# Start-up phase: the low split of the first weight quarter moved to GpSimd, and the TensorE warm-up matmuls reshaped

A Trainium2 kernel in raw Bass, reviewed for correctness before it was run.

## The reference

~~~python
import jax, jax.numpy as jnp
from jax import lax
import numpy as np
D_MODEL = 1024
BATCH = 1
SEQ = 256
DEPTH = 2
N_HEADS = 8
N_KV_HEADS = 2
HEAD_DIM = 64
ATTN_WIDTH = N_HEADS * HEAD_DIM
KV_WIDTH = N_KV_HEADS * HEAD_DIM
WINDOW = 128
ROT_DIM = HEAD_DIM // 4
ROPE_THETA = 500000.0
HGRN_HEADS = 4
HGRN_HEAD_DIM = 128
HGRN_WIDTH = HGRN_HEADS * HGRN_HEAD_DIM
CHUNK = 64
NORM_EPS = 1e-6
MASK_VALUE = -1e30
SPLITS = (ATTN_WIDTH, KV_WIDTH, KV_WIDTH, ATTN_WIDTH,
          HGRN_WIDTH, HGRN_WIDTH, HGRN_WIDTH, HGRN_WIDTH,
          D_MODEL, D_MODEL)
IN_WIDTH = 2 * ATTN_WIDTH + 2 * KV_WIDTH + 4 * HGRN_WIDTH + 2 * D_MODEL
def rms_norm(x, w):
    xf = x.astype(jnp.float32)
    y = xf * lax.rsqrt(jnp.mean(xf * xf, axis=-1, keepdims=True) + NORM_EPS)
    return (y * w.astype(jnp.float32)).astype(x.dtype)
def partial_rope(x, positions):
    half = ROT_DIM // 2
    inv_freq = jnp.power(ROPE_THETA, -jnp.arange(half, dtype=jnp.float32) * (2.0 / ROT_DIM))
    ang = positions.astype(jnp.float32)[..., None] * inv_freq
    cos = jnp.cos(ang)[:, :, None, :]
    sin = jnp.sin(ang)[:, :, None, :]
    xr = x[..., :ROT_DIM].astype(jnp.float32)
    x1, x2 = xr[..., :half], xr[..., half:]
    rot = jnp.concatenate([x1 * cos - x2 * sin, x2 * cos + x1 * sin], axis=-1)
    return jnp.concatenate([rot.astype(x.dtype), x[..., ROT_DIM:]], axis=-1)
def sliding_window_attention(q, k, v, sinks):
    B, T = q.shape[0], q.shape[1]
    nb = T // WINDOW
    G = N_HEADS // N_KV_HEADS
    qb = q.astype(jnp.float32).reshape(B, nb, WINDOW, N_KV_HEADS, G, HEAD_DIM) * (HEAD_DIM ** -0.5)
    def band(a):
        a = a.astype(jnp.float32).reshape(B, nb, WINDOW, N_KV_HEADS, HEAD_DIM)
        prev = jnp.pad(a[:, :-1], ((0, 0), (1, 0), (0, 0), (0, 0), (0, 0)))
        return jnp.concatenate([prev, a], axis=2)
    kb, vb = band(k), band(v)
    blk = jnp.arange(nb)[:, None]
    qpos = blk * WINDOW + jnp.arange(WINDOW)[None, :]
    kpos = (blk - 1) * WINDOW + jnp.arange(2 * WINDOW)[None, :]
    delta = qpos[:, :, None] - kpos[:, None, :]
    mask = (delta >= 0) & (delta < WINDOW) & (kpos[:, None, :] >= 0)
    s = jnp.einsum('bnqhgd,bnkhd->bhgnqk', qb, kb)
    s = jnp.where(mask, s, MASK_VALUE)
    sink = sinks.astype(jnp.float32).reshape(N_KV_HEADS, G)[None, :, :, None, None, None]
    m = jnp.maximum(jnp.max(s, axis=-1, keepdims=True), sink)
    p = jnp.exp(s - m)
    p = p / (jnp.sum(p, axis=-1, keepdims=True) + jnp.exp(sink - m))
    o = jnp.einsum('bhgnqk,bnkhd->bnqhgd', p, vb)
    return o.reshape(B, T, ATTN_WIDTH)
def hgrn2_recurrence(q, k, v, logf):
    B, T, H, Dk = q.shape
    Dv = v.shape[-1]
    n = T // CHUNK
    def chunks(a):
        return a.reshape(B, n, CHUNK, H, a.shape[-1]).transpose(1, 0, 3, 2, 4)
    causal = jnp.tril(jnp.ones((CHUNK, CHUNK), dtype=bool))[:, :, None]
    def step(S, blk):
        qc, kc, vc, gc = blk
        G = jnp.cumsum(gc, axis=-2)
        diff = G[:, :, :, None, :] - G[:, :, None, :, :]
        decay = jnp.exp(jnp.where(causal, diff, MASK_VALUE))
        scores = jnp.einsum('bhtd,bhsd,bhtsd->bhts', qc, kc, decay)
        o = (jnp.einsum('bhts,bhsv->bhtv', scores, vc)
             + jnp.einsum('bhtd,bhdv->bhtv', qc * jnp.exp(G), S))
        G_end = G[:, :, -1:, :]
        S = (S * jnp.exp(G_end)[:, :, 0, :, None]
             + jnp.einsum('bhsd,bhsv->bhdv', kc * jnp.exp(G_end - G), vc))
        return S, o
    S0 = jnp.zeros((B, H, Dk, Dv), jnp.float32)
    _, o = lax.scan(step, S0, (chunks(q), chunks(k), chunks(v), chunks(logf)))
    return o.transpose(1, 0, 3, 2, 4).reshape(B, T, H, Dv)
def first_inputs(seed: int = 0) -> dict:
    key = jax.random.key(seed)
    ks = jax.random.split(key, 12)
    f32 = jnp.float32
    x = jax.random.normal(ks[0], (BATCH, SEQ, D_MODEL), f32)
    offsets = jax.random.randint(ks[1], (BATCH, 1), 0, 1024, dtype=jnp.int32)
    positions = (jnp.arange(SEQ, dtype=jnp.int32)[None, :] + offsets).astype(jnp.int32)
    norm_w = 1.0 + 0.02 * jax.random.normal(ks[2], (DEPTH, D_MODEL), f32)
    w_in = jax.random.normal(ks[3], (DEPTH, D_MODEL, IN_WIDTH), f32) * D_MODEL ** -0.5
    attn_sinks = 0.5 * jax.random.normal(ks[4], (DEPTH, N_HEADS), f32)
    hgrn_norm_w = 1.0 + 0.02 * jax.random.normal(ks[5], (DEPTH, HGRN_HEAD_DIM), f32)
    w_up_attn = jax.random.normal(ks[6], (DEPTH, ATTN_WIDTH, D_MODEL), f32) * ATTN_WIDTH ** -0.5
    w_up_hgrn = jax.random.normal(ks[7], (DEPTH, HGRN_WIDTH, D_MODEL), f32) * HGRN_WIDTH ** -0.5
    w_out = jax.random.normal(ks[8], (DEPTH, D_MODEL, D_MODEL), f32) * D_MODEL ** -0.5
    lb_logits = 0.1 * jax.random.normal(ks[9], (DEPTH, HGRN_WIDTH), f32)
    final_norm_w = 1.0 + 0.02 * jax.random.normal(ks[10], (D_MODEL,), f32)
    return {'x': x, 'positions': positions, 'norm_w': norm_w, 'w_in': w_in,
            'attn_sinks': attn_sinks, 'hgrn_norm_w': hgrn_norm_w, 'w_up_attn': w_up_attn,
            'w_up_hgrn': w_up_hgrn, 'w_out': w_out, 'lb_logits': lb_logits,
            'final_norm_w': final_norm_w}
def first_block(x, positions, norm_w, w_in, attn_sinks, hgrn_norm_w, w_up_attn, w_up_hgrn,
              w_out, lb_logits, final_norm_w):
    B, T, _ = x.shape
    split_points = [int(s) for s in np.cumsum(SPLITS)[:-1]]
    lb_soft = jax.nn.softmax(lb_logits.astype(jnp.float32), axis=0)
    lb_all = jnp.cumsum(lb_soft, axis=0) - lb_soft[0]
    for layer in range(DEPTH):
        h = rms_norm(x, norm_w[layer])
        proj = h @ w_in[layer]
        (q, k, v, z_attn, q_h, f_h, i_h, g_h, gate_attn, gate_hgrn) = jnp.split(proj, split_points, axis=-1)
        q = partial_rope(q.reshape(B, T, N_HEADS, HEAD_DIM), positions)
        k = partial_rope(k.reshape(B, T, N_KV_HEADS, HEAD_DIM), positions)
        v = v.reshape(B, T, N_KV_HEADS, HEAD_DIM)
        a = sliding_window_attention(q, k, v, attn_sinks[layer]).astype(x.dtype) * jax.nn.silu(z_attn)
        lb = lb_all[layer]
        fx = f_h.astype(jnp.float32)
        logf = jnp.log(lb + (1.0 - lb) * jax.nn.sigmoid(fx))
        kin = (1.0 - lb) * jax.nn.sigmoid(-fx)
        qin = jax.nn.silu(q_h.astype(jnp.float32))
        heads = lambda t: t.reshape(B, T, HGRN_HEADS, HGRN_HEAD_DIM)
        o = hgrn2_recurrence(heads(qin), heads(kin), heads(i_h.astype(jnp.float32)), heads(logf))
        o = o * lax.rsqrt(jnp.mean(o * o, axis=-1, keepdims=True) + NORM_EPS) * hgrn_norm_w[layer].astype(jnp.float32)
        b = o.reshape(B, T, HGRN_WIDTH).astype(x.dtype) * jax.nn.silu(g_h)
        merged = (jax.nn.sigmoid(gate_attn) * (a @ w_up_attn[layer])
                  + jax.nn.sigmoid(gate_hgrn) * (b @ w_up_hgrn[layer]))
        x = x + merged @ w_out[layer]
    return rms_norm(x, final_norm_w)
DEPTH_2 = 1
N_ATT_HEADS = 8
ATT_WIDTH = N_ATT_HEADS * HEAD_DIM
Q_BLOCK = 128
CONV_WIDTH = 512
CONV_K = 3
N_GROUPS = 4
EXPERTS_PER_GROUP = 4
N_EXPERTS = N_GROUPS * EXPERTS_PER_GROUP
TOP_K_IN_GROUP = 2
D_EXPERT = 256
PLE_DIM = 256
EPS = 1e-6
NEG_INF = -1e30
PROJ_SIZES = (ATT_WIDTH, ATT_WIDTH, ATT_WIDTH, N_ATT_HEADS,
              CONV_WIDTH, CONV_WIDTH, CONV_WIDTH, D_MODEL, D_MODEL)
PROJ_WIDTH = 3 * ATT_WIDTH + N_ATT_HEADS + 3 * CONV_WIDTH + 2 * D_MODEL
def rms_norm_2(x, g):
    xf = x.astype(jnp.float32)
    y = xf * lax.rsqrt(jnp.mean(xf * xf, axis=-1, keepdims=True) + EPS)
    return (y * g.astype(jnp.float32)).astype(x.dtype)
def split_offsets():
    offs, acc = [], 0
    for s in PROJ_SIZES[:-1]:
        acc += s
        offs.append(acc)
    return offs
def forgetting_attention(q, k, v, log_f):
    b, s, h, d = q.shape
    n_blocks = s // Q_BLOCK
    c = jnp.cumsum(log_f, axis=1).transpose(0, 2, 1)
    qh = q.transpose(0, 2, 1, 3)
    kh = k.transpose(0, 2, 1, 3)
    vh = v.transpose(0, 2, 1, 3)
    q_blocks = jnp.moveaxis(qh.reshape(b, h, n_blocks, Q_BLOCK, d), 2, 0)
    c_blocks = jnp.moveaxis(c.reshape(b, h, n_blocks, Q_BLOCK), 2, 0)
    key_pos = jnp.arange(s)
    scale = HEAD_DIM ** -0.5
    def one_block(args):
        qb, cqb, blk = args
        q_pos = blk * Q_BLOCK + jnp.arange(Q_BLOCK)
        logits = jnp.einsum('bhqd,bhkd->bhqk', qb, kh).astype(jnp.float32) * scale
        logits = logits + (cqb[..., :, None] - c[..., None, :])
        causal = key_pos[None, :] <= q_pos[:, None]
        logits = jnp.where(causal, logits, NEG_INF)
        probs = jax.nn.softmax(logits, axis=-1)
        return jnp.einsum('bhqk,bhkd->bhqd', probs.astype(vh.dtype), vh)
    out = lax.map(one_block, (q_blocks, c_blocks, jnp.arange(n_blocks)))
    out = out.transpose(1, 0, 3, 2, 4).reshape(b, s, h * d)
    return out
def causal_short_conv(u, w):
    s = u.shape[1]
    u_pad = jnp.pad(u, ((0, 0), (CONV_K - 1, 0), (0, 0)))
    y = w[0] * u_pad[:, 0:s]
    for j in range(1, CONV_K):
        y = y + w[j] * u_pad[:, j:j + s]
    return y
def hierarchical_moe(h, w_rg, b_rg, w_re, b_re, w_gate, w_up, w_down):
    b, s, d = h.shape
    ht = h.reshape(b * s, d)
    g_logits = (ht @ w_rg + b_rg).astype(jnp.float32)
    g_prob = jax.nn.softmax(g_logits, axis=-1)
    g_val, g_idx = lax.top_k(g_prob, 1)
    e_logits = (ht @ w_re + b_re).astype(jnp.float32)
    e_logits = e_logits.reshape(-1, N_GROUPS, EXPERTS_PER_GROUP)
    e_in = jnp.take_along_axis(e_logits, g_idx[:, :, None], axis=1)[:, 0]
    e_prob = jax.nn.softmax(e_in, axis=-1)
    e_val, e_idx = lax.top_k(e_prob, TOP_K_IN_GROUP)
    e_val = e_val / jnp.sum(e_val, axis=-1, keepdims=True)
    gate = g_val * e_val
    global_idx = g_idx * EXPERTS_PER_GROUP + e_idx
    combine = jnp.sum(jax.nn.one_hot(global_idx, N_EXPERTS, dtype=jnp.float32)
                      * gate[..., None], axis=1)
    a = jnp.einsum('td,edf->tef', ht, w_gate)
    u = jnp.einsum('td,edf->tef', ht, w_up)
    hid = jax.nn.silu(a) * u * combine[..., None].astype(ht.dtype)
    out = jnp.einsum('tef,efd->td', hid, w_down)
    return out.reshape(b, s, d)
def second_inputs(seed: int = 0) -> dict:
    key = jax.random.key(seed)
    ks = jax.random.split(key, 24)
    L, D = DEPTH_2, D_MODEL
    f32 = jnp.float32
    def nrm(k, shape, scale):
        return jax.random.normal(k, shape, f32) * scale
    def gain(k, shape):
        return 1.0 + 0.05 * jax.random.normal(k, shape, f32)
    return {
        "x": nrm(ks[0], (BATCH, SEQ, D), 1.0),
        "p": nrm(ks[1], (DEPTH_2, BATCH, SEQ, PLE_DIM), 1.0),
        "attn_norm_g": gain(ks[2], (L, D)),
        "w_in": nrm(ks[3], (L, D, PROJ_WIDTH), D ** -0.5),
        "b_f": 1.0 + 3.0 * jax.random.uniform(ks[4], (L, N_ATT_HEADS), f32),
        "q_norm_g": gain(ks[5], (L, HEAD_DIM)),
        "k_norm_g": gain(ks[6], (L, HEAD_DIM)),
        "conv_w": nrm(ks[7], (L, CONV_K, CONV_WIDTH), CONV_K ** -0.5),
        "w_out_att": nrm(ks[8], (L, ATT_WIDTH, D), ATT_WIDTH ** -0.5),
        "w_out_conv": nrm(ks[9], (L, CONV_WIDTH, D), CONV_WIDTH ** -0.5),
        "w_o": nrm(ks[10], (L, D, D), D ** -0.5),
        "ffn_norm_g": gain(ks[11], (L, D)),
        "w_rg": nrm(ks[12], (L, D, N_GROUPS), D ** -0.5),
        "b_rg": nrm(ks[13], (L, N_GROUPS), 0.01),
        "w_re": nrm(ks[14], (L, D, N_EXPERTS), D ** -0.5),
        "b_re": nrm(ks[15], (L, N_EXPERTS), 0.01),
        "w_gate": nrm(ks[16], (L, N_EXPERTS, D, D_EXPERT), D ** -0.5),
        "w_up": nrm(ks[17], (L, N_EXPERTS, D, D_EXPERT), D ** -0.5),
        "w_down": nrm(ks[18], (L, N_EXPERTS, D_EXPERT, D), D_EXPERT ** -0.5),
        "ple_norm_g": gain(ks[19], (L, D)),
        "w_pg": nrm(ks[20], (L, D, D), D ** -0.5),
        "w_ple": nrm(ks[21], (L, PLE_DIM, D), PLE_DIM ** -0.5),
    }
def second_block(x, p, attn_norm_g, w_in, b_f, q_norm_g, k_norm_g, conv_w, w_out_att,
              w_out_conv, w_o, ffn_norm_g, w_rg, b_rg, w_re, b_re, w_gate, w_up, w_down,
              ple_norm_g, w_pg, w_ple):
    b, s, _ = x.shape
    offs = split_offsets()
    for i in range(DEPTH_2):
        h = rms_norm_2(x, attn_norm_g[i])
        proj = h @ w_in[i]
        q, k, v, f_logit, cb, cc, cu, ga, gb = jnp.split(proj, offs, axis=-1)
        q = rms_norm_2(q.reshape(b, s, N_ATT_HEADS, HEAD_DIM), q_norm_g[i])
        k = rms_norm_2(k.reshape(b, s, N_ATT_HEADS, HEAD_DIM), k_norm_g[i])
        v = v.reshape(b, s, N_ATT_HEADS, HEAD_DIM)
        log_f = jax.nn.log_sigmoid(f_logit.astype(jnp.float32) + b_f[i].astype(jnp.float32))
        y_att = forgetting_attention(q, k, v, log_f)
        y_conv = cb * causal_short_conv(cc * cu, conv_w[i])
        merged = (jax.nn.sigmoid(ga) * (y_att @ w_out_att[i])
                  + jax.nn.sigmoid(gb) * (y_conv @ w_out_conv[i]))
        x = x + merged @ w_o[i]
        h2 = rms_norm_2(x, ffn_norm_g[i])
        x = x + hierarchical_moe(h2, w_rg[i], b_rg[i], w_re[i], b_re[i],
                                 w_gate[i], w_up[i], w_down[i])
        h3 = rms_norm_2(x, ple_norm_g[i])
        x = x + jax.nn.sigmoid(h3 @ w_pg[i]) * (p[i] @ w_ple[i])
    return x
def setup_inputs(seed=0):
    out = dict(first_inputs(seed))
    for name, value in second_inputs(seed + 1).items():
        if name != "x":
            out[name + "_2"] = value
    return out
def reference(
    x, positions, norm_w, w_in, attn_sinks, hgrn_norm_w, w_up_attn, w_up_hgrn, w_out, lb_logits,
    final_norm_w, p_2, attn_norm_g_2, w_in_2, b_f_2, q_norm_g_2, k_norm_g_2, conv_w_2,
    w_out_att_2, w_out_conv_2, w_o_2, ffn_norm_g_2, w_rg_2, b_rg_2, w_re_2, b_re_2, w_gate_2,
    w_up_2, w_down_2, ple_norm_g_2, w_pg_2, w_ple_2,
):
    x = first_block(
        x, positions, norm_w, w_in, attn_sinks, hgrn_norm_w, w_up_attn, w_up_hgrn, w_out,
        lb_logits, final_norm_w,
    )
    return second_block(
        x, p_2, attn_norm_g_2, w_in_2, b_f_2, q_norm_g_2, k_norm_g_2, conv_w_2, w_out_att_2,
        w_out_conv_2, w_o_2, ffn_norm_g_2, w_rg_2, b_rg_2, w_re_2, b_re_2, w_gate_2, w_up_2,
        w_down_2, ple_norm_g_2, w_pg_2, w_ple_2,
    )
_drawn_inputs = setup_inputs
def setup_inputs(seed=0):
    import zlib
    import numpy as np
    out = dict(_drawn_inputs(seed))
    spreads = {}
    factors = {'attn_sinks': 8.0,
     'lb_logits': 6.515,
     'q_norm_g_2': 3.968,
     'k_norm_g_2': 4.785,
     'b_rg_2': 3.176,
     'b_re_2': 21.435,
     'ple_norm_g_2': 6.364}
    for name, (base, spread) in spreads.items():
        noise = np.random.default_rng([zlib.crc32(name.encode()), seed]).standard_normal(out[name].shape)
        drawn = base * np.exp(spread * noise) if base else spread * noise
        out[name] = __import__('jax').numpy.asarray(drawn.astype(out[name].dtype))
    for name, factor in factors.items():
        out[name] = (out[name] * factor).astype(out[name].dtype)
    return out
~~~

## The kernel before

This version passed the check below.

Parts that the change does not touch are left out, as marked.

~~~python
from contextlib import ExitStack
import numpy as np
import concourse.bass as bass
from concourse import mybir
F32 = mybir.dt.float32
F32R = mybir.dt.float32r
I32 = mybir.dt.int32
U8 = mybir.dt.uint8
U32 = mybir.dt.uint32
ALU = mybir.AluOpType
ACT = mybir.ActivationFunctionType
AX = mybir.AxisListType.X
P = 128
TT = 2
D = 1024
HEAD = 64
KT = D // P
W = 512
RING = 3
EPS = 1e-6
MASKED = -1e30
LEVELS = ["quad", 3, 4, 5, 6, 7, 8]
GATE_FLOOR = -43.0
N_MASKS = len(LEVELS) - 3
# ... lines 25 to 44 left out
TM = T2 + NT2
EXPERTS = 16
STEPS = 16
# ... lines 48 to 54 left out
EXPERT_TILES = step_tiles()
AT_TILE = {key: TM + 1 + i for i, key in enumerate(EXPERT_TILES)}
TG = TM + 1 + len(EXPERT_TILES)
WHOLE_TILES = [AT_TILE["up%d" % part, s] for s in range(3, STEPS - 1, 4) for part in range(2)]
WINDOWS = [(0, 1), (0,), (1,), (1,)]
LAST_PIECES = [(0, 0, W), (1, 0, W // 2), (1, W // 2, W)]
OUT_PIECES = [(tt, 0, W) for tt in range(TT)] + [(tt, W + a, W + b) for tt, a, b in LAST_PIECES]
# ... lines 62 to 106 left out
COLS = ["norm_w", "attn_norm", "final_norm", "lb", "hgrn", "ffn_norm", "ple_norm", "conv", "q_gain", "k_gain"]
COL_COUNT = dict(norm_w=2 * KT, attn_norm=KT, final_norm=KT, lb=2 * 4, hgrn=2, ffn_norm=KT,
# ... lines 109 to 113 left out
N_COLS = _n
LAYER_COLS = 4 + 4 + 1 + 8
def build(nc, A, out):
    ctx = ExitStack()
    with ctx:
        def sb(name, shape, dt=F32):
            return ctx.enter_context(nc.sbuf_tensor("sb_" + name, shape, dt))
        def sem(name):
            return ctx.enter_context(nc.semaphore(name))
        raw = sb("raw", [P, RING, 2048])
        w_hi = sb("w_hi", [P, RING, 2048], F32R)
        w_lo = sb("w_lo", [P, RING, 2048], F32R)
        x = sb("x", [P, TT, D])
        xm = sb("xm", [P, TT * D])
# ... lines 128 to 153 left out
        arena_end = nc.sbuf_base
        ident = sb("ident", [P, P])
        amask = sb("amask", [P, 4, P])
        lmask = sb("lmask", [P, N_MASKS, 32], U8)
# ... lines 158 to 215 left out
        E = [xm[:, 0:1024], xm[:, 1024:2048]]
# ... lines 217 to 245 left out
        pl, pg = pl_t, pg_t
        raws = [raw[:, i, :] for i in range(RING)] + [raw3[:, :]]
        his = [w_hi[:, i, :] for i in range(RING)] + [w_hi3[:, :]]
        los = [w_lo[:, i, :] for i in range(RING)] + [w_lo3[:, :]]
        xT = raw3[:, :].rearrange("p (k t) -> p k t", k=KT)
        x_hi, x_lo = (t[:, :].rearrange("p (t k q) -> p t k q", t=TT, k=KT) for t in (w_hi3, w_lo3))
# ... lines 252 to 279 left out
        mm = [ctx.enter_context(nc.psum_tensor(f"mm{i}", [P, 1024], F32)) for i in range(2)]
        aux = [ctx.enter_context(nc.psum_tensor(f"aux{i}", [P, 1024], F32)) for i in range(2)]
# ... lines 282 to 296 left out
        names = ("ident_ready", "iota_ready", "amask_ready", "cols_ready", "setup_pe", "lb_in", "lb_exp",
# ... lines 298 to 309 left out
                 "scatter_ready", "y_half", "tail_T_ready", "pg_half",
                 "pg_ready", "final_ready", "out_done", "selneg_ready", "tri_ready", "setup_chain", "angle_chain", "level_seen", "load_begun", "first_loaded0", "first_loaded1", "quarter_hi", "quarter_lo", "half_loaded0", "half_loaded1", "first_quarter", "x_half_T", "half_hi", "half_lo",
                 "dve_chain", "act_chain", "pool_chain")
        S = {n: sem(n) for n in names}
# ... lines 314 to 421 left out
            sp.wait_ge(S["out_done"], 16 * len(OUT_PIECES))
        @block.gpsimd
        def _(pool):
            angle_count = [0]
            def step(ins):
                angle_count[0] += 1
                ins.then_inc(S["angle_chain"], 1)
                pool.wait_ge(S["angle_chain"], angle_count[0])
            def rope_angles():
                inv_freq = [float(np.float32(np.power(np.float32(500000.0), np.float32(-i * (2.0 / 16))))) for i in range(8)]
                pool.wait_ge(in_pos, 16)
                step(pool.tensor_copy(st[:, 56:58], pos_i[:]))
                for i in range(8):
                    ins = pool.tensor_scalar(rope_t[:, 0, :, i], st[:, 56:58], inv_freq[i], None, ALU.mult)
                step(ins)
                step(pool.tensor_scalar(rope_t[:, 1], rope_t[:, 0], 1.0 / (2 * np.pi), None, ALU.mult))
                step(pool.tensor_scalar(rope_t[:, 1], rope_t[:, 1], 12582912.0, None, ALU.add))
                step(pool.tensor_scalar(rope_t[:, 1], rope_t[:, 1], 12582912.0, None, ALU.subtract))
                part1 = 6.28125
                part2 = 2029.0 / 2 ** 20
                part3 = 2 * np.pi - part1 - part2
                for c in (part1, part2, part3):
                    step(pool.tensor_scalar(rope_t[:, 2], rope_t[:, 1], c, None, ALU.mult))
                    step(pool.tensor_tensor(rope_t[:, 0], rope_t[:, 0], rope_t[:, 2], ALU.subtract))
                step(pool.tensor_scalar(rope_t[:, 4], rope_t[:, 0], np.pi / 2, None, ALU.add))
                step(pool.tensor_scalar(rope_t[:, 3], rope_t[:, 4], float(np.pi), 2 * np.pi, ALU.is_gt, ALU.mult))
                step(pool.tensor_tensor(rope_t[:, 4], rope_t[:, 4], rope_t[:, 3], ALU.subtract))
                step(pool.tensor_copy(rope_t[:, 5], rope_t[:, 0]))
                top = 3.1415925
                pool.tensor_scalar(rope_t[:, 4:6], rope_t[:, 4:6], top, -top, ALU.min, ALU.max).then_inc(S["rope_in"], 1)
            pool.memset(ident[:], 0.0).then_inc(S["pool_chain"], 1)
            pool.wait_ge(S["pool_chain"], 1)
            pool.affine_select(out=ident[:], in_=ident[:], compare_op=ALU.not_equal, fill=1.0, base=0,
                               pattern=[[-1, P]], channel_multiplier=1).then_inc(S["ident_ready"], 1)
            pool.iota(iota_t, pattern=[[1, P]], base=0, channel_multiplier=0).then_inc(S["iota_ready"], 1)
            pool.iota(iota_s, pattern=[[0, N_MASKS]], base=0, channel_multiplier=1).then_inc(S["iota_ready"], 1)
            load_rows(pool, rows[1:], in_rows)
            for b in range(4):
                i = pool.memset(amask[:, b, :], 0.0)
            i.then_inc(S["pool_chain"], 1)
            pool.wait_ge(S["pool_chain"], 2)
            pool.affine_select(out=amask[:, 0, :], in_=amask[:, 0, :], compare_op=ALU.is_gt, fill=MASKED, base=0,
                               pattern=[[1, P]], channel_multiplier=-1)
            for b in (1, 3):
                i = pool.affine_select(out=amask[:, b, :], in_=amask[:, b, :], compare_op=ALU.is_ge, fill=MASKED,
                                       base=0, pattern=[[-1, P]], channel_multiplier=1)
            i.then_inc(S["amask_ready"], 1)
            pool.wait_ge(in_x[1], 16)
            pool.dma_start(lcols_all[:, :, LAYER_COLS - 8:], A["attn_sinks"].partition_broadcast(P)).then_inc(in_sinks, 16)
            pool.dma_start(pos_i[:].unsqueeze(2), A["positions"].rearrange("(t p one) -> p t one", p=P, one=1),
                           allow_slow_non_contiguous=True).then_inc(in_pos, 16)
            rope_angles()
            pool.dma_start(ffn_gain[:], A["ffn_norm_g_2"].rearrange("(p k) -> p k", k=KT)).then_inc(S["ffn_gain_in"], 16)
            pool.wait_ge(S["pT_ready"], 6)
            pool.memset(wf_hi[:].bitcast(F32), 0.0)
            pool.memset(wf_lo[:].bitcast(F32), 0.0).then_inc(S["wf_zero"], 1)
            pool.wait_ge(S["b_ready"], 2)
            pool.memset(selneg, 0.0).then_inc(S["pool_chain"], 1)
            pool.memset(tri, 1.0).then_inc(S["pool_chain"], 1)
            pool.wait_ge(S["pool_chain"], 4)
            sel3 = selneg.rearrange("h (g c) -> h g c", g=8)
            pool.affine_select(out=sel3, in_=sel3, compare_op=ALU.not_equal, fill=-1.0, base=0,
                               pattern=[[-1, 8], [0, P]], channel_multiplier=1).then_inc(S["pool_chain"], 1)
            pool.wait_ge(S["pool_chain"], 5)
            pool.affine_select(out=sel3, in_=sel3, compare_op=ALU.not_equal, fill=-1.0, base=-64,
                               pattern=[[-1, 8], [0, P]], channel_multiplier=1).then_inc(S["selneg_ready"], 1)
            pool.affine_select(out=tri[:, 0:P], in_=tri[:, 0:P], compare_op=ALU.is_ge, fill=0.0, base=0,
                               pattern=[[1, P]], channel_multiplier=-1).then_inc(S["tri_ready"], 1)
            pool.wait_ge(S["aT_lo_ready"], 5)
            pool.iota(counted[:, 0:256], pattern=[[1, 256]], base=1, channel_multiplier=0).then_inc(S["iota_done"], 1)
            pool.iota(counted[:, 256:258], pattern=[[P, 2]], base=1, channel_multiplier=1).then_inc(S["iota_done"], 1)
            def of_x(t, tt):
                return t[:, tt, :, 64:128].rearrange("p k q -> p q k")
            def late_low(tt):
                return pool.tensor_tensor(of_x(x_lo, tt), x[:, tt, W:2 * W].rearrange("p (q k) -> p q k", k=KT),
# ... lines 497 to 504 left out
                               ).then_inc(S["quarter_ready"], 1)
        @block.tensor
        def _(pe):
            pe.sem_inc(tile_done, RING)
            for p in range(2):
                pe.sem_inc(mm_free[p], 1)
                pe.sem_inc(aux_free[p], 1)
            def products(dst, lhs, k, tt, rhs, start, stop):
                a_hi = lhs[0][:, k, tt * P:(tt + 1) * P]
                a_lo = lhs[1][:, k, tt * P:(tt + 1) * P]
                pe.matmul(dst, a_hi, rhs[0], start=start, stop=False, skip_group_check=True)
                pe.matmul(dst, a_hi, rhs[1], start=False, stop=False, skip_group_check=True)
                return pe.matmul(dst, a_lo, rhs[0], start=False, stop=stop, skip_group_check=True)
            def tile_parts(t, n, width=2048):
                return [w[slot(t)][:, 0:width].rearrange("p (k n) -> p k n", n=n) for w in (his, los)]
            def use_tile(t, sofar, body, n, width=2048, first_half=None):
                if first_half is None:
                    pe.wait_ge(lo_split, sofar + (RING + 1))
                body(tile_parts(t, n, width)).then_inc(tile_done, 1)
            def products_T(dst, w, k, c, acts, start, stop):
                cs = slice(c * P, (c + 1) * P)
                pe.matmul(dst, w[0][:, k, cs], acts[0][:, k, :], start=start, stop=False, skip_group_check=True)
                pe.matmul(dst, w[0][:, k, cs], acts[1][:, k, :], start=False, stop=False, skip_group_check=True)
                return pe.matmul(dst, w[1][:, k, cs], acts[0][:, k, :], start=False, stop=stop, skip_group_check=True)
            def first_products(dst, w, acts, acts_wait, first_half):
                for k in range(2):
                    if first_half == 1 and k == 0:
                        pe.wait_ge(S["first_quarter"], 1)
                    else:
                        pe.wait_ge(S["half_hi"], first_half)
                    acts_wait(k)
                    for c in range(4):
                        cs = slice(c * P, (c + 1) * P)
                        for a in range(2):
                            pe.matmul(dst[:, c * 256:(c + 1) * 256], w[0][:, k, cs], acts[a][:, k, :],
                                      start=k == 0 and a == 0 and c % 2 == 0, stop=False, skip_group_check=True)
                pe.wait_ge(S["half_lo"], first_half)
                for k in range(2):
                    for c in range(4):
                        pe.matmul(dst[:, c * 256:(c + 1) * 256], w[1][:, k, c * P:(c + 1) * P], acts[0][:, k, :],
                                  start=False, stop=False, skip_group_check=True)
            def group_T(tiles, first, sofar, acts, turn, acts_wait=None, between=None, mid=None, first_half=None):
                pair, value = turn
                pe.wait_ge(mm_free[pair], value)
                for j in range(len(tiles)):
                    def body(parts):
                        for k in range(4):
                            if first_half is not None and j == 0 and k == 2:
                                pe.wait_ge(lo_split, sofar + (RING + 1))
                            if mid is not None and j == 0 and k == 2:
                                mid()
                            if first_half is not None and j == 1 and k == 0:
                                pe.wait_ge(S["half_lo"], first_half + 1)
                            if first_half is not None and j == 1 and k == 2:
                                pe.wait_ge(lo_split, sofar + (RING + 2))
                            if first_half is not None and j == 0 and k < 2:
                                if k == 0:
                                    first_products(mm[pair], parts, acts, acts_wait, first_half)
                                continue
                            if acts_wait is not None:
                                acts_wait(j * 4 + k)
                            for c in range(4):
                                last = products_T(mm[pair][:, c * 256:(c + 1) * 256], parts, k, c,
                                                  [a[:, j * 4:j * 4 + 4] for a in acts],
                                                  j == 0 and k == 0 and c % 2 == 0, j == len(tiles) - 1 and k == 3)
                        return last
                    use_tile(first + j, sofar + j, body, W, first_half=first_half)
                    if between is not None:
                        between(j)
            def group(tiles, first, sofar, lhs, turn, lhs_wait=None, between=None, mid=None, in_aux=False, first_half=None, mid_at=2):
                pair, value = turn
                banks, free = (aux, aux_free) if in_aux else (mm, mm_free)
                n_tiles = len(tiles)
                for j, tile in enumerate(tiles):
                    nk, n = tile[2], tile[4]
                    if j == 0:
                        pe.wait_ge(free[pair], value)
                    def body(parts):
                        for k in range(nk):
                            if first_half is not None and k == 0:
                                pe.wait_ge(S["half_lo"], first_half + j)
                            if first_half is not None and k == 2:
                                pe.wait_ge(lo_split, sofar + (RING + 1 + j))
                            if mid is not None and j == 0 and k == mid_at:
# ... lines 589 to 595 left out
                        return last
                    use_tile(first + j, sofar + j, body, n, nk * n, first_half)
                    if between is not None:
                        between(j)
# ... lines 600 to 605 left out
            def transposes(turn, blocks):
                ps = begin(turn)
                for i, b in enumerate(blocks):
                    last = pe.transpose(ps[:, i * P:(i + 1) * P], b, ident[:])
                end(turn, last)
            def x_transposes(turn, h, halves):
# ... lines 612 to 636 left out
                    for i in (j, n + j):
                        last = pe.matmul(ps[:, i * keys:(i + 1) * keys], qpart(heads[i], qtt), kpart(heads[i], keys),
                                         start=True, stop=not bias2)
                    if bias2:
                        for i in (j, n + j):
                            r, h = slice(64 * (i // n), 64 * (i // n) + 64), heads[i]
                            last = pe.matmul(ps[:, i * keys:(i + 1) * keys], selneg[r, h * P:(h + 1) * P], cT[r, 0:keys],
                                             start=False, stop=True)
                end(turn, last)
            def p_transposes(turn, u, n):
                pe.wait_ge(S["p_normed"], n * 3 + (u + 1))
                transposes(turn, [s_ring[:, u % 2, i * P:(i + 1) * P] for i in range(8)])
            def pv(turn, u, n, vpart, shared):
                pe.wait_ge(S["pT_ready"], n * 3 + (u + 1))
                ps = begin(turn)
                p_of = pT[:, :].rearrange("p (m q) -> p m q", q=P)
                if u == 0 and shared:
                    for kv in range(2):
                        for odd in range(2):
                            last = pe.matmul(ps[64 * odd:64 * odd + 64, 2 * kv * P:2 * (kv + 1) * P], vpart(4 * kv, 0),
                                             p_of[:, 4 * kv:4 * kv + 4, :].rearrange("p (c o) q -> p c o q", o=2)[:, :, odd, :],
                                             start=True, stop=True, skip_group_check=True)
                elif u == 0:
                    for h in range(8):
                        last = pe.matmul(ps[64 * (h % 2):64 * (h % 2) + 64, h // 2 * P:(h // 2 + 1) * P], vpart(h, 0),
                                         p_of[:, h, :], start=True, stop=True, skip_group_check=True)
                else:
                    for c in range(2):
                        for kt in range(2):
                            for odd in range(2):
                                i = 2 * c + odd
                                last = pe.matmul(ps[64 * odd:64 * odd + 64, c * P:(c + 1) * P], vpart(unit_heads(u)[i], kt),
                                                 p_of[:, 2 * i + kt, :], start=kt == 0, stop=kt == 1, skip_group_check=True)
                end(turn, last)
            def keep_busy(times):
                for i in range(times):
                    pe.matmul(aux[0][:, W:W + P], ident[:], ident[:], start=True, stop=True)
            pe.wait_ge(S["ident_ready"], 1)
            keep_busy(4)
            pe.wait_ge(in_norm_w, 16)
            pe.transpose(mm[1][:, 0:2 * KT], colrows[0:2 * KT, :], ident[0:2 * KT, 0:2 * KT]).then_inc(S["setup_pe"], 1)
            keep_busy(2)
            pe.wait_ge(in_x[0], 16)
            begin((1, 1))
            for k in range(4):
                for tt in range(TT):
                    last = pe.transpose(aux[1][:, k * 256 + tt * P:k * 256 + (tt + 1) * P], x[:, tt, k * P:(k + 1) * P], ident[:])
                if k == 1:
                    last.then_inc(S["x_half_T"], 1)
            end((1, 1), last)
            keep_busy(2)
            for L in range(2):
                def job(name):
                    return AUX1.turn(name, L)
                def level(j):
                    name = f"L{j}"
                    pe.wait_ge(S["W_ready"], level_count(j, L))
                    ps = begin(job(name))
                    e = E[j % 2 == 0] if j != "quad" else None
                    if j == 8:
                        for h in range(4):
                            last = pe.matmul(ps[:, h * P:(h + 1) * P], e[:, h * 256:h * 256 + P],
                                             e[:, h * 256 + P:h * 256 + 256], start=True, stop=True)
                    elif j == 7:
                        for i in range(8):
                            rows_ = slice(64 * (i % 2), 64 * (i % 2) + 64)
                            last = pe.matmul(ps[rows_, (i // 2) * 64:(i // 2 + 1) * 64], e[:, i * P:i * P + 64],
                                             e[:, i * P + 64:(i + 1) * P], start=True, stop=True, skip_group_check=True)
                    else:
                        a, b = (fT, logf) if j == "quad" else (e, e)
                        for i in range(8):
                            for n in range(0, 4, 2 if j == 6 else 1):
                                keys = i * P + 32 * n
                                queries = keys + 32 if j == 6 else keys
                                last = pe.matmul(ps[32 * n:32 * n + 32, i * 32:(i + 1) * 32], a[:, keys:keys + 32],
                                                 b[:, queries:queries + 32], start=True, stop=True, skip_group_check=True)
                    end(job(name), last)
                def hgrn_out():
                    pe.wait_ge(S["acc_ready"], L + 1)
                    pe.wait_ge(S["near_spread"], 4 * L + 4)
                    pe.wait_ge(S["sc128_ready"], L + 1)
                    pe.wait_ge(S["vh_ready"], L + 1)
                    ps = begin(job("OH"))
                    for h in range(4):
                        v0, v1 = (vh[:, tt, h * P:(h + 1) * P] for tt in range(2))
                        pe.matmul(ps[:, h * P:(h + 1) * P], acc[:, 2 * h * P:(2 * h + 1) * P], v0, start=True, stop=True)
                        dst = ps[:, W + h * P:W + (h + 1) * P]
                        pe.matmul(dst, acc[:, (2 * h + 1) * P:(2 * h + 2) * P], v1, start=True, stop=False)
# ... lines 725 to 746 left out
                def col_transposes():
                    if L == 0:
                        pe.wait_ge(in_rows, 16 * 9)
                        pe.transpose(mm[1][:, W:W + N_COLS], colrows, ident[0:N_COLS, 0:N_COLS]).then_inc(S["setup_pe"], 1)
                after = {0: [col_transposes], 1: [lambda: spread_r(job("RB"), L + 1)], 6: [lambda: level("quad")], 8: [lambda: level(3)],
                         9: [lambda: level(4)], 10: [q_transposes, k_transposes],
# ... lines 753 to 767 left out
                for i, name in enumerate(GROUPS1[:11]):
                    form = group_T if name in ("fh", "qh", "z") else group
                    form(B1_TILES[t:t + 2], t, L * NT1 + t, hT, MM1.turn(name, L),
                         hT_part(L * 2) if i == 0 else None, between_from(t),
                         (lambda: x_transposes(job("N1"), 1, L * 2 + 2)) if i == 0 else None,
                         first_half=L * 2 + 1 if i == 0 else None)
                    if i == 0:
                        pe.wait_ge(S["cols_ready"], 1)
# ... lines 776 to 836 left out
            for i, name in enumerate(GROUPS2[:10]):
                form = group_T if name in ("cc", "cu", "cb") else group
                form(B2_TILES[t:t + 2], T2 + t, T2 + t, hT, MM2.turn(name), hT_part(4) if i == 0 else None,
                     between_from(t), (lambda: x_transposes(job("N1"), 1, 6)) if i == 0 else None,
                     first_half=5 if i == 0 else None)
                t += 2
            for i, name in enumerate(("b0", "a0", "b1", "a1")):
# ... lines 844 to 870 left out
            def late_transposes():
                ps = begin(job("R1"))
                for tt in range(TT):
# ... lines 874 to 877 left out
                    for k in range(4):
                        last = pe.transpose(ps[:, k * 256 + tt * P:k * 256 + (tt + 1) * P], x[:, tt, (4 + k) * P:(5 + k) * P], ident[:])
                end(job("R1"), last)
            def ranks():
# ... lines 882 to 909 left out
            ple(1, 1, 1).then_inc(tile_done, 1)
            keep_busy(3)
            pe.wait_ge(S["pick_ready"], 2)
            pe.wait_ge(S["x_hi_ready"], 3)
# ... lines 914 to 976 left out
            def hidden_T(s):
# ... lines 978 to 980 left out
                for k in range(2):
                    for w in WINDOWS[s % 4]:
                        last = pe.transpose(aux[1][:, W + k * 256 + w * P:W + k * 256 + (w + 1) * P],
                                            hid[:, s % 2, w, k * P:(k + 1) * P], ident[:])
                last.then_inc(S["eT_ready"], 1)
            def down(s):
# ... lines 987 to 1024 left out
            def tail_transposes(h, m):
                pe.wait_ge(x_ready, 9 + 2 * h + m)
                for kk in (4 * h + 2 * m, 4 * h + 2 * m + 1):
                    for tt in range(TT):
                        last = pe.transpose(tail_T(kk)[:, tt * P:(tt + 1) * P], x[:, tt, kk * P:(kk + 1) * P], ident[:])
                last.then_inc(S["tail_T_ready"], 1)
            scatter(0, 0)
# ... lines 1032 to 1062 left out
        def _(act):
# ... lines 1064 to 1076 left out
            def hi(t, width, sofar, loads):
                act.wait_ge(raw_loaded[slot(t)], loads)
                act.wait_ge(tile_done, sofar + 1)
                act.activation(w_hi[:, slot(t), 0:width], raw[:, slot(t), 0:width], ACT.Copy).then_inc(hi_split, 1)
            def hi_in_halves(t, sofar, loads, stage):
                act.wait_ge(S["half_loaded%d" % (t % NT1)], stage * 16 + 16)
                act.wait_ge(tile_done, sofar + 1)
                act.activation(w_hi[:, slot(t), 0:1024], raw[:, slot(t), 0:1024], ACT.Copy).then_inc(S["half_hi"], 1)
                act.wait_ge(raw_loaded[slot(t)], loads)
                act.activation(w_hi[:, slot(t), 1024:2048], raw[:, slot(t), 1024:2048], ACT.Copy).then_inc(hi_split, 1)
            def squares(h, halves):
                if halves is not None:
# ... lines 1089 to 1134 left out
            act.wait_ge(S["half_loaded0"], 16)
            act.activation(w_hi[:, 0, 0:W], raw[:, 0, 0:W], ACT.Copy).then_inc(S["first_quarter"], 1)
            act.wait_ge(aux_ready[1], 1)
            first_high(2)
            first_high(3)
            act.activation(w_hi[:, 0, W:1024], raw[:, 0, W:1024], ACT.Copy).then_inc(S["half_hi"], 1)
            act.wait_ge(raw_loaded[0], 32)
            act.activation(w_hi[:, 0, 1024:2048], raw[:, 0, 1024:2048], ACT.Copy).then_inc(hi_split, 1)
            squares(0, None)
            hi_in_halves(1, 1, 32, 0)
# ... lines 1145 to 1397 left out
            for tt in range(TT):
                ins = act.activation(diag[:, tt, :], ident[:], ACT.Copy, scale=slot_of[:, tt:tt + 1])
            ins.then_inc(S["slot_diag_ready"], 1)
            act.wait_ge(S["ffn_gain_in"], 16)
# ... lines 1402 to 1494 left out
        def _(dve):
# ... lines 1496 to 1533 left out
            def low(t, width, sofar):
                dve.wait_ge(hi_split, sofar + RING + 1)
                tt_(w_lo[:, slot(t), 0:width], raw[:, slot(t), 0:width], w_hi[:, slot(t), 0:width].bitcast(F32), ALU.subtract
                    ).then_inc(lo_split, 1)
            def low_first_half(t, n):
                dve.wait_ge(S["half_hi"], n + 1)
                tt_(w_lo[:, slot(t), 0:1024], raw[:, slot(t), 0:1024], w_hi[:, slot(t), 0:1024].bitcast(F32), ALU.subtract
                    ).then_inc(S["half_lo"], 1)
            def low_second_half(t, sofar):
                dve.wait_ge(hi_split, sofar + RING + 1)
                tt_(w_lo[:, slot(t), 1024:2048], raw[:, slot(t), 1024:2048], w_hi[:, slot(t), 1024:2048].bitcast(F32), ALU.subtract
                    ).then_inc(lo_split, 1)
            link(dve.memset(one[:, 0:1], EPS))
# ... lines 1547 to 1562 left out
            def make_diag():
                for tt in range(TT):
                    ins = ts_(diag[:, tt, :], ident[:], r[:, tt:tt + 1], ALU.mult)
                ins.then_inc(S["diag_ready"], 1)
            def take_rB(turn):
# ... lines 1568 to 1631 left out
                p = s_ring[:, u % 2, :].rearrange("p (h k) -> p h k", h=nh)
                tt_(p, p, ast[:, 0, a:a + nh].unsqueeze(2).broadcast_to([P, nh, 1024 // nh]), ALU.mult
                    ).then_inc(S["p_normed"], 1)
            def merge(turn, done, gate, c, n, other=None):
                pair, value = turn
                dve.wait_ge(tile_done, done)
                dve.wait_ge(S["gate_ready"], n)
                mine = by_half_of(gate, c)
                ins = tt_(mine, mine, mm[pair][:, :], ALU.mult)
                release(ins, mm_free[pair], value)
                if other is not None:
                    link(tt_(mine, mine, by_half_of(other, c), ALU.add))
                    dve.sem_inc(S["merged"], 1)
            def rest_H(turn, c, use):
                pair, value = turn
                dve.wait_ge(aux_ready[pair], value)
                for j in range(2):
                    k = 4 * c + 2 * j
                    dve.wait_ge(hT_hi_ready, use * KT + (k + 2))
                    tt_(hT_lo[:, k:k + 2, :].rearrange("p k t -> p (k t)"), aux[pair][:, j * W:(j + 1) * W],
                        hT_hi[:, k:k + 2, :].rearrange("p k t -> p (k t)").bitcast(F32), ALU.subtract).then_inc(hT_lo_ready, 2)
                dve.wait_ge(hT_lo_ready, use * KT + (4 * c + 4))
                dve.sem_inc(aux_free[pair], 1)
            def add_x(turn, done, c, banks=mm, free=mm_free):
                pair, value = turn
                dve.wait_ge(tile_done, done)
                cs = slice(c * W, (c + 1) * W)
                ins = tt_(x[:, :, cs], x[:, :, cs], banks[pair][:, :].rearrange("p (t n) -> p t n", t=TT), ALU.add)
                release(ins, free[pair], value)
            def first_low(k):
                dve.wait_ge(hT_hi_ready, k + 1)
                dve.scalar_tensor_tensor(out=hT_lo[:, k, :], in0=aux[1][:, k * 256:(k + 1) * 256], scalar=gain[:, k:k + 1],
                                         in1=hT_hi[:, k, :].bitcast(F32), op0=ALU.mult, op1=ALU.subtract).then_inc(hT_lo_ready, 1)
            dve.wait_ge(S["x_half_T"], 1)
            dve.wait_ge(hT_hi_ready, 2)
            first_low(0)
            first_low(1)
            dve.wait_ge(S["first_quarter"], 1)
            tt_(w_lo[:, 0, 0:W], raw[:, 0, 0:W], w_hi[:, 0, 0:W].bitcast(F32), ALU.subtract)
            dve.wait_ge(aux_ready[1], 1)
            dve.wait_ge(hT_hi_ready, 4)
            first_low(2)
            first_low(3)
            dve.wait_ge(hT_lo_ready, 4)
            dve.sem_inc(aux_free[1], 1)
            dve.wait_ge(S["half_hi"], 1)
            tt_(w_lo[:, 0, W:1024], raw[:, 0, W:1024], w_hi[:, 0, W:1024].bitcast(F32), ALU.subtract).then_inc(S["half_lo"], 1)
            low_second_half(0, 0)
            for h in range(2):
                dve.wait_ge(in_x[h], 16)
                dve.sem_inc(x_ready, 1)
            low_first_half(1, 1)
            rest_T(AUX1.turn("N1"), 1, gain, 0)
            low_second_half(1, 1)
            def take_cols():
                dve.wait_ge(S["setup_pe"], 2)
                hold(dve.tensor_copy(cols[:], mm[1][:, W:W + N_COLS]))
                dve.sem_inc(S["cols_ready"], 1)
                lb0 = cols[:, COL_AT["lb"]:COL_AT["lb"] + 4]
                lb1 = cols[:, COL_AT["lb"] + 4:COL_AT["lb"] + 8]
                hold(tt_(hst[:, 16:20], lb0, lb1, ALU.max))
                tt_(hst[:, 8:12], lb0, hst[:, 16:20], ALU.subtract)
                hold(tt_(hst[:, 12:16], lb1, hst[:, 16:20], ALU.subtract))
                dve.sem_inc(S["lb_in"], 1)
            def bounds():
                dve.wait_ge(S["lb_exp"], 1)
                hold(tt_(hst[:, 16:20], hst[:, 0:4], hst[:, 4:8], ALU.add))
                hold(dve.reciprocal(hst[:, 20:24], hst[:, 16:20]))
                tt_(lower, hst[:, 0:4], hst[:, 20:24], ALU.mult)
                hold(tt_(lower_next, hst[:, 4:8], hst[:, 20:24], ALU.mult))
                tt_(lcols_all[:, 0, 0:4], lower, lower, ALU.subtract)
                dve.tensor_copy(lcols_all[:, 0, 8:9], cols[:, COL_AT["hgrn"]:COL_AT["hgrn"] + 1])
                hold(dve.memset(lcols_all[:, 0, 4:8], 1.0))
                hold(tt_(lcols_all[:, 0, 4:8], lcols_all[:, 0, 4:8], lcols_all[:, 0, 0:4], ALU.subtract))
                dve.wait_ge(in_sinks, 16)
            def later_gains():
                a = COL_AT["norm_w"]
                for layer in range(2):
                    dve.tensor_copy(gains_all[:, layer, :], cols[:, a + layer * KT:a + (layer + 1) * KT])
                tt_(gains_all[:, 2, :], cols[:, COL_AT["final_norm"]:COL_AT["final_norm"] + KT],
                    cols[:, COL_AT["attn_norm"]:COL_AT["attn_norm"] + KT], ALU.mult)
                ts_(one[:, 2:3], cols[:, COL_AT["q_gain"]:COL_AT["q_gain"] + 1], 0.125, ALU.mult)
                hold(tt_(hst[:, 16:20], lower, lower_next, ALU.add))
                dve.tensor_copy(lcols_all[:, 1, 8:9], cols[:, COL_AT["hgrn"] + 1:COL_AT["hgrn"] + 2])
                hold(tt_(lcols_all[:, 1, 0:4], hst[:, 16:20], lower, ALU.subtract))
# ... lines 1717 to 2049 left out
            def constants():
# ... lines 2051 to 2063 left out
                dve.memset(wr[:, :, 20:32], 0.0)
                tt_(fold, ident[:, 0:20], ident[:, 32:52], ALU.add)
                link(tt_(wr[:, :, 0:20], wr[:, :, 0:20], gains_of("ffn_norm").unsqueeze(2).broadcast_to([P, KT, 20]), ALU.mult))
                for j in (2, 3):
                    ins = tt_(fold, fold, ident[:, 32 * j:32 * j + 20], ALU.add)
                    if j == 2:
                        link(ins)
# ... lines 2071 to 2286 left out
def kernel(**inputs):
# ... lines 2288 to 2291 left out
    for name, value in inputs.items():
        a = np.ascontiguousarray(value)
        arrays[f"in_{name}"] = a
        ap = nc.dram_tensor(f"in_{name}", a.shape, mybir.dt.from_np(a.dtype), kind="ExternalInput").ap()
# ... lines 2296 to 2298 left out
    out = nc.dram_tensor("out", (1, TT * P, D), F32, kind="ExternalOutput").ap()
# ... lines 2300 to 2303 left out
~~~

## The change

The start of the kernel is bound by the chain that splits the first weight tile into high and low parts while VectorE also prepares the low half of the activations. The low part of the first 512 columns goes to GpSimd, which is idle then, and `first_quarter` gets a second count that tells TensorE and VectorE that it is done. The warm-up matmuls become single wide ones that stream the identity two, three or four times through a broadcast operand, so TensorE stays busy with fewer instructions.

~~~diff
--- before.py
+++ after.py
@@ -455,8 +455,11 @@
                                pattern=[[-1, P]], channel_multiplier=1).then_inc(S["ident_ready"], 1)
             pool.iota(iota_t, pattern=[[1, P]], base=0, channel_multiplier=0).then_inc(S["iota_ready"], 1)
             pool.iota(iota_s, pattern=[[0, N_MASKS]], base=0, channel_multiplier=1).then_inc(S["iota_ready"], 1)
             load_rows(pool, rows[1:], in_rows)
+            pool.wait_ge(S["first_quarter"], 1)
+            pool.tensor_tensor(w_lo[:, 0, 0:W], raw[:, 0, 0:W], w_hi[:, 0, 0:W].bitcast(F32), ALU.subtract
+                               ).then_inc(S["first_quarter"], 1)
             for b in range(4):
                 i = pool.memset(amask[:, b, :], 0.0)
             i.then_inc(S["pool_chain"], 1)
             pool.wait_ge(S["pool_chain"], 2)
@@ -538,8 +541,10 @@
                         for a in range(2):
                             pe.matmul(dst[:, c * 256:(c + 1) * 256], w[0][:, k, cs], acts[a][:, k, :],
                                       start=k == 0 and a == 0 and c % 2 == 0, stop=False, skip_group_check=True)
                 pe.wait_ge(S["half_lo"], first_half)
+                if first_half == 1:
+                    pe.wait_ge(S["first_quarter"], 2)
                 for k in range(2):
                     for c in range(4):
                         pe.matmul(dst[:, c * 256:(c + 1) * 256], w[1][:, k, c * P:(c + 1) * P], acts[0][:, k, :],
                                   start=False, stop=False, skip_group_check=True)
@@ -670,22 +675,25 @@
                 end(turn, last)
             def keep_busy(times):
                 for i in range(times):
                     pe.matmul(aux[0][:, W:W + P], ident[:], ident[:], start=True, stop=True)
+            def keep_streaming(n):
+                pe.matmul(aux[0][:, W:W + n * P].rearrange("p (a b) -> p a b", a=n), ident[:],
+                          ident[:, :].unsqueeze(1).broadcast_to([P, n, P]), start=True, stop=True)
             pe.wait_ge(S["ident_ready"], 1)
-            keep_busy(4)
+            keep_streaming(4)
             pe.wait_ge(in_norm_w, 16)
             pe.transpose(mm[1][:, 0:2 * KT], colrows[0:2 * KT, :], ident[0:2 * KT, 0:2 * KT]).then_inc(S["setup_pe"], 1)
-            keep_busy(2)
+            keep_streaming(2)
             pe.wait_ge(in_x[0], 16)
             begin((1, 1))
             for k in range(4):
                 for tt in range(TT):
                     last = pe.transpose(aux[1][:, k * 256 + tt * P:k * 256 + (tt + 1) * P], x[:, tt, k * P:(k + 1) * P], ident[:])
                 if k == 1:
                     last.then_inc(S["x_half_T"], 1)
             end((1, 1), last)
-            keep_busy(2)
+            keep_streaming(3)
             for L in range(2):
                 def job(name):
                     return AUX1.turn(name, L)
                 def level(j):
@@ -1665,18 +1673,17 @@
             dve.wait_ge(S["x_half_T"], 1)
             dve.wait_ge(hT_hi_ready, 2)
             first_low(0)
             first_low(1)
-            dve.wait_ge(S["first_quarter"], 1)
-            tt_(w_lo[:, 0, 0:W], raw[:, 0, 0:W], w_hi[:, 0, 0:W].bitcast(F32), ALU.subtract)
             dve.wait_ge(aux_ready[1], 1)
             dve.wait_ge(hT_hi_ready, 4)
             first_low(2)
             first_low(3)
             dve.wait_ge(hT_lo_ready, 4)
             dve.sem_inc(aux_free[1], 1)
             dve.wait_ge(S["half_hi"], 1)
             tt_(w_lo[:, 0, W:1024], raw[:, 0, W:1024], w_hi[:, 0, W:1024].bitcast(F32), ALU.subtract).then_inc(S["half_lo"], 1)
+            dve.wait_ge(S["first_quarter"], 2)
             low_second_half(0, 0)
             for h in range(2):
                 dve.wait_ge(in_x[h], 16)
                 dve.sem_inc(x_ready, 1)
~~~

## The check

The check is the build for the chip, then a run in the instruction-level simulator with its race detector on. The run must end, and the outputs must be finite and agree with the reference within bounds. The ways it can end:

A. it passes
B. a data race: two accesses to the same memory (SBUF, PSUM or DRAM) that nothing orders, a PSUM bank conflict among them
C. a semaphore race: a wait that different increments can meet, or an increment or clear that is not ordered with a wait and can change what the wait sees
D. deadlock or hang: instructions wait on each other for ever, whether the build finds the cycle, the simulator stops, or the run times out
E. NaN or inf turns up in an output or on the way
F. wrong values: finite, but they differ from the reference by more than the check allows
G. a read of memory that was never written or still holds another tile's data, or an access out of bounds
H. the build refuses the kernel: no space, an operand or instruction that the hardware rules do not allow, or a check of the builder such as low-precision accumulation
I. the chip stops the program with an error

## The review, before the run

**`w_lo[:, 0, 0:W]`, the moved write.** The writer is now Pool and the reader is TensorE in `first_products`, where `w[1][:, 0, ...]` is exactly columns 0 to 511. Before, `half_lo` covered this quarter because VectorE wrote both parts in order. Now `half_lo` covers only `W:1024`. The added `pe.wait_ge(S["first_quarter"], 2)` stands ahead of the loop over `w[1]`, under `first_half == 1`. The later stages use `first_half` 3 and 5, where `low_first_half` still writes all 1024 columns.

**Inputs of the Pool op.** ACT writes `w_hi[:, 0, 0:W]` after `act.wait_ge(S["half_loaded0"], 16)` and then increments `first_quarter`. Pool waits for 1, so both the DMA into `raw` and the ACT write come before its reads.

**Reuse of slot 0.**
- `raw`: VectorE takes `dve.wait_ge(S["first_quarter"], 2)` before `low_second_half(0, 0)`, which raises `lo_split`. Anything that waits on that count is therefore also behind Pool's read. The reload code is not shown, but it had to wait for VectorE's reads before.
- `w_hi`: ACT overwrites it after `tile_done`, which TensorE raises only after it has seen `first_quarter` at 2.
- `w_lo`: the next VectorE write to these columns follows its own wait for 2.

**Semaphore counts.** ACT adds 1, Pool waits for 1 and adds 1, and the total is 2. The two increments are ordered by Pool's wait, so only ACT's can meet a wait for 1. The waits are Pool 1, TensorE 1 then 2, and VectorE 2. The sequence runs once. The removed `tt_` carried no increment, so no other count shifts.

**The VectorE wait for 1 that was dropped.** `first_low(2)` and `first_low(3)` have `aux_ready[1]` and `hT_hi_ready`. The read of `raw[:, 0, W:1024]` has `half_hi`. The release of `aux_free[1]` still follows `hT_hi_ready` at 4, so ACT's reads of `aux[1]` are covered.

**Deadlock.** Pool now stalls ahead of `amask`, `in_sinks`, `in_pos` and the rope angles. ACT reaches `first_quarter` through x, the norm gains and the transposes. From Pool these need `ident_ready`, which comes earlier. `col_transposes` needs `in_rows`, and those loads are also issued before the stall. VectorE waits on `in_sinks` in `bounds`, defined after the first-tile code and fed by `lb_exp`. No cycle is visible.

**Operand rules.** Pool writes an F32R tile from F32 and bitcast operands. `late_low` already runs a `pool.tensor_tensor` into `x_lo`, a view of `w_lo3`, which is a matmul operand like `w_lo`. No PSUM operand is involved. The subtraction is the same fp32 arithmetic.

**Warm-up matmuls.** The largest output is `aux[0][:, 512:1024]`: 512 fp32 columns, exactly the second 2 KiB bank of that tensor. That is the one-bank limit the Trainium skill gives in "PSUM — Partial Sum Buffer". Output and moving operand are both `[P, n, P]`, and the moving one has step 0 in its middle dimension, a legal read pattern. All three calls are ahead of the layer loop in TensorE order, and the only turn begun by then is `(1, 1)`, on `aux[1]`. They start and stop in one instruction, and later groups in this bank start with their own clear, as they had to after `keep_busy`.

**Least trust.** The Pool write is no longer in VectorE's program order. If some start-up scratch of VectorE overlays `w_lo` slot 0 in the lines left out, it may no longer be ordered with that write. The visible aliases `E`, `xT`, `x_hi` and `x_lo` use `xm`, `raw3`, `w_hi3` and `w_lo3`. `colrows` is read after the first tile, so it cannot lie there. Next comes the builder's acceptance of a broadcast moving operand with a three-dimensional output.

Chances: A 86, B 4, C 2, D 2, E 0.5, F 1, G 1, H 3, I 0.5.

Forecast: A.

## The result

The version passed the check. It also gave the right result on a Trainium2 chip.

## An earlier try

An earlier version of this change failed with a data race:

~~~text
RaceCondition: Single-core race (core 0)
WRITE(sb_raw) without proper synchronization with prior op READ(sb_raw) which is Pool instruction #19, but this WRITE is only synchronized with Pool instructions through #9. The current op is SDMA packets on HWDGE queue of SP (qSPDynamicHW) engines 0,1,2,3,4,5,6,7,8,9,10,11,12,13,14,15 (#8 on engine 0).
Prior Instruction I-836 :  PL TensorTensor wait:S[first_quarter]>=1 out=[dt.float32r@sb_w_lo_set:[[6144, 128], [1, 512]]] in=[dt.float32@sb_raw_set:[[6144, 128], [1, 512]], dt.float32@sb_w_hi_set:[[6144, 128], [1, 512]]] op=AluOpType.subtract  update:S[first_quarter]++1
Current Instruction I-90 :  SP DMACopy out=[dt.float32@sb_raw_set:[[6144, 128], [512, 2], [1, 512]]] in=[dt.float32@in_w_in_set+2753792:[[5376, 128], [688128, 2], [1, 512]]] queue=qSPDynamicHW mode=Copy oob_is_err=True cce_op=AluOpType.bypass single_packet=False ant_dge_precooked=True  update:S[raw_loaded0]+=16
~~~

From that version to this one:

~~~diff
--- before.py
+++ after.py
@@ -1676,18 +1676,19 @@
             first_low(1)
             dve.wait_ge(aux_ready[1], 1)
             dve.wait_ge(hT_hi_ready, 4)
             first_low(2)
             first_low(3)
             dve.wait_ge(hT_lo_ready, 4)
             dve.sem_inc(aux_free[1], 1)
             dve.wait_ge(S["half_hi"], 1)
             tt_(w_lo[:, 0, W:1024], raw[:, 0, W:1024], w_hi[:, 0, W:1024].bitcast(F32), ALU.subtract).then_inc(S["half_lo"], 1)
+            dve.wait_ge(S["first_quarter"], 2)
             low_second_half(0, 0)
             for h in range(2):
                 dve.wait_ge(in_x[h], 16)
                 dve.sem_inc(x_ready, 1)
             low_first_half(1, 1)
             rest_T(AUX1.turn("N1"), 1, gain, 0)
             low_second_half(1, 1)
             def take_cols():
                 dve.wait_ge(S["setup_pe"], 2)
~~~

## Which parts matter

Each of these was run through the same check:

- the change without its part at lines 459 to 459 (from `for b in range(4):`) of the kernel before: deadlocked ("DeadlockException: Deadlock detected! / simulate(): machine quiescent with 35 timeline(s) still parked — deadlock: /   core 0 I-5724: parked on SemWait { wait: SyncWait { sync_type: semaphore, id: 110, ant_name: Some("aux_ready1"), wait_mode: sem_ge_imm, wait_value: Some(2), wait_reg: None }, receive_overhead_ns: 8 }")
- the change without its part at lines 542 to 542 (from `for k in range(2):`) of the kernel before: failed with a data race ("RaceCondition: Single-core race (core 0) / READ(sb_w_lo) without proper synchronization with prior op WRITE(sb_w_lo) which is Pool instruction #19, but this READ is only synchronized with Pool instructions through #9. / Prior Instruction I-836 :  PL TensorTensor wait:S[first_quarter]>=1 out=[dt.float32r@sb_w_lo_set:[[6144, 128], [1, 512]]] in=[dt.float32@sb_raw_set:[[6144, 128], [1, 512]], dt.float32@sb_w_hi_set:[[6144, 128], [1, 512]]] op=AluOpType.subtract  update:S[first_quarter]++1")

## Why

**The reload of `raw` slot 0.** Pool now reads `raw[:, 0, 0:W]`, and SP later loads new weights over it. The earlier try lacked only `dve.wait_ge(S["first_quarter"], 2)` ahead of `low_second_half(0, 0)`. It failed with a data race: the SP DMA into `sb_raw` against the read by the Pool `TensorTensor`. With that one line the version passes, so the line is what orders the reload.

The route is an inference, because SP's code is left out. `low_second_half` raises `lo_split`, and VectorE now does so only after Pool's increment. TensorE already waited for 2 in the earlier try, and the DMA was still unordered. The reload therefore does not get its order from TensorE's progress.

**The read of `w_lo` by TensorE.** Before the change VectorE wrote columns 0 to 511 and then 512 to 1023 in one stream, so `pe.wait_ge(S["half_lo"], first_half)` covered both. Now VectorE raises `half_lo` after `W:1024` alone, and its own wait for 2 comes one line later. `half_lo` thus says nothing about Pool's quarter. The run without `pe.wait_ge(S["first_quarter"], 2)` failed with a race between TensorE's read of `sb_w_lo` and Pool's write, although VectorE's wait was in place.

The two waits guard different accesses, and as placed neither replaces the other. Moving VectorE's wait ahead of its `W:1024` subtraction might have covered both through `half_lo`, at the price of a later increment; not run.

**The count of `first_quarter`.** ACT adds one after its copy into `w_hi[:, 0, 0:W]`. Pool waits for 1 and adds the second. Pool's wait orders the two increments, so a wait for 2 always means that Pool's write is complete. The condition `if first_half == 1` keeps the TensorE wait to the first tile of the run, the only one split this way.

The run without the Pool instructions deadlocked. Nothing else raises the count to 2, so TensorE stays in `first_products`, at `k == 0` of the first tile. `mid()`, which runs `x_transposes`, comes later in that body, at `k == 2`. VectorE is held as well, ahead of `low_second_half(0, 0)`. The printed waiter needs `aux_ready1` at 2. That fits the transposes that TensorE never reached, though the engine of the printed instruction is not named.

**Pool's position in its stream.** Pool stops for ACT before it builds `amask` and issues the later loads. What ACT's first work visibly needs from Pool is already out: `ident_ready` is raised ahead of the new wait. `load_rows`, whose rows `col_transposes` needs later, is issued ahead of it too. The full version ended, so no cycle exists. A placement ahead of the `ident` code would make TensorE wait for `ident_ready` while Pool waits for ACT, and ACT's earlier work may depend on TensorE; not run.

**The warm-up matmuls.** `keep_streaming(4)` writes 4 × 128 = 512 fp32 columns from `W`, exactly one bank. The results are not used. The build accepted the broadcast moving operand and the three-dimensional output. No run tried the change without this part, and n = 5 would leave both the bank and the tensor; not run.

**Not settled.** No timing is shown, so the gain is open. The SP waits and the full list of buffer aliases are in lines left out; the clean race check stands in for them.

## On a chip

The version also gave the right result on a Trainium2 chip, so correctness is not left to the simulator alone; the speed is open. The Trainium skill's "SBUF — State Buffer" says that a VectorE instruction with two SBUF inputs contends with a GpSimd instruction that reads SBUF, so Pool's subtraction may block against VectorE's own, and nothing shown measures that.

## The review in hindsight

The forecast was right. The step that decided it is the one on `raw`: "VectorE takes `dve.wait_ge(S["first_quarter"], 2)` before `low_second_half(0, 0)`, which raises `lo_split`." The earlier try failed for want of exactly that line. The step on `w_lo`, "Now `half_lo` covers only `W:1024`", is equally confirmed by the run without TensorE's wait.

The two doubts that the review ranked highest came to nothing. It put its least trust in a possible overlay of VectorE scratch on `w_lo` slot 0, and next in the builder's view of the broadcast operand. The runs show that the two waits for 2, which the review had checked, are each needed where they stand. The reload of `raw` rests on a chain from Pool through VectorE whose last link, SP's own wait, is not shown. The review closed that place by inference, since the reload had to wait for VectorE's reads before, and it said that the reload code was not shown.

## What to carry to other kernels

When an instruction moves to another engine, list every later access that its old place in program order covered: readers of its output, and also writers that reuse its inputs or its output. Each needs an order that passes through the completion of the instruction on the new engine. List as well the earlier accesses that its old place put it behind. Here the reader of `w_lo` and the reload of `raw` are covered by separate waits, and runs with either one missing gave a race. Check also that the semaphore standing for the old work, such as `half_lo`, still speaks for all the bytes its waiters read.
